# A change to a kernel

A Trainium2 kernel in raw Bass. Each change is traced through the code before it is run; then its result is given, and at the end why.

## The inputs

From the reference program:

~~~python
D_MODEL = 1024
BATCH = 1
SEQ = 512
DEPTH = 2
N_MIXERS = 2
MIX_WIDTH = D_MODEL
X_WIDTH = D_MODEL // 4
N_X_HEADS = 4
X_HEAD_DIM = X_WIDTH // N_X_HEADS
SEQ_MIX_WIDTH = MIX_WIDTH - X_WIDTH
LIN_HEAD_DIM = 128
N_LIN_HEADS = SEQ_MIX_WIDTH // LIN_HEAD_DIM
CONV_WIDTH = 4
CHUNK = 64
SB_HEAD_DIM = 64
N_SB_HEADS = SEQ_MIX_WIDTH // SB_HEAD_DIM
SB_BLOCK = 128
N_MEM = 256
D_FF = 4 * D_MODEL
EPS = 1e-6
N_A_LAYERS = (DEPTH + 1) // 2
N_B_LAYERS = DEPTH // 2
IN_A = 4 * SEQ_MIX_WIDTH + 2 * N_LIN_HEADS + X_WIDTH
IN_B = 3 * SEQ_MIX_WIDTH + X_WIDTH
DEPTH_2 = 1
HG_HEADS = 8
HG_DK = 128
HG_DV = D_MODEL // HG_HEADS
HG_KW = HG_HEADS * HG_DK
HG_VW = HG_HEADS * HG_DV
HG_CHUNK = 32
CONV_WIDTH_2 = D_MODEL
CONV_K = 31
IN_SIZES = (HG_KW, HG_KW, HG_VW, HG_VW, CONV_WIDTH_2, CONV_WIDTH_2, D_MODEL, D_MODEL)
IN_SPLITS = tuple(int(s) for s in np.cumsum(IN_SIZES)[:-1])
N_IN = sum(IN_SIZES)
PEER_HEADS = 8
PEER_NKEYS = 128
PEER_EXPERTS = PEER_NKEYS * PEER_NKEYS
def setup_inputs(seed=0):
    out = dict(first_inputs(seed))
    for name, value in second_inputs(seed + 1).items():
        if name != "x":
            out[name + "_2"] = value
    return out
def setup_inputs(seed=0):
    import zlib
    import numpy as np
    out = dict(_drawn_inputs(seed))
    spreads = {}
    factors = {'mem_norm': 3.521,
     'dt_bias_a': 8.0,
     'ada_b_2': 7.698,
     'norm1_g_2': 8.0,
     'lb_logits_2': 3.765,
     'hg_norm_g_2': 8.0,
     'conv_b_2': 64.0,
     'conv_ln_g_2': 64.0,
     'conv_ln_b_2': 64.0,
     'norm2_g_2': 40.023,
     'final_g_2': 7.812}
    for name, (base, spread) in spreads.items():
        noise = np.random.default_rng([zlib.crc32(name.encode()), seed]).standard_normal(out[name].shape)
        drawn = base * np.exp(spread * noise) if base else spread * noise
        out[name] = jnp.asarray(drawn.astype(out[name].dtype))
    for name, factor in factors.items():
        out[name] = (out[name] * factor).astype(out[name].dtype)
    return out
~~~

## The kernel

This version passes the check below. Parts that the changes do not touch are left out, as marked.

~~~python
from contextlib import ExitStack
import concourse.bass as bass
from concourse import mybir
F32 = mybir.dt.float32
F32R = mybir.dt.float32r
U32 = mybir.dt.uint32
ALU = mybir.AluOpType
ACT = mybir.ActivationFunctionType
AX_X = mybir.AxisListType.X
P = 128
SEQ = 512
D = 1024
DT = D // P
TT = SEQ // P
# ... lines 15 to 21 left out
LH = MW // P
HC = 32 + LH
# ... lines 24 to 66 left out
        self.sem, self.n, self.bank, self.use = sem, n, bank, use
# ... lines 68 to 70 left out
        self.slot, self.load, self.before = slot, load, before
        self.then, self.split, self.own, self.high, self.space = None, None, None, None, None
def build(nc, a, out):
    ctx = ExitStack()
    with ctx:
        def sb(name, shape, dt=F32):
            return ctx.enter_context(nc.sbuf_tensor(name, shape, dt))
        def sem(name):
            return ctx.enter_context(nc.semaphore(name))
        ring = sb("weight_ring", [P, RING, UNIT_K * UNIT_N])
        X = sb("residual", [P, DT, SEQ])
        with nc.sbuf_tensor("split_normed", [P, DT, SEQ], F32R) as split_H:
            pass
        H = sb("normed", [P, DT, SEQ])
        with nc.sbuf_tensor("split_branch", [P, DT, SEQ], F32R) as split_Y:
            pass
        Y = sb("branch", [P, DT, SEQ])
# ... lines 88 to 91 left out
        ident = sb("ident", [P, P])
# ... lines 93 to 95 left out
        causal = sb("causal", [P, P])
# ... lines 97 to 113 left out
        psum = [ctx.enter_context(nc.psum_tensor(f"bank{i}", [P, 512], F32)) for i in range(8)]
# ... lines 115 to 127 left out
        psum_full = sem("psum_full")
        bank_out = [sem(f"bank_read{i}") for i in range(8)]
# ... lines 130 to 139 left out
        def aux(bank):
            count["aux"] += 1
            uses[bank] += 1
            return Tile(psum_full, count["aux"], bank, uses[bank])
# ... lines 144 to 228 left out
        qkv_units, qkv_tiles = [], []
        cross = [{"sc": [[] for _ in range(XH)], "turn": [[] for _ in range(XH)], "out": []}]
        l2_sums = []
        def beside(i):
# ... lines 233 to 235 left out
                yield "scores", i // 3
            if i < 3 * XH and i % 3 == 2:
                yield "turn0", i // 3
# ... lines 239 to 244 stand in the diff
            if i % 2 == 0:
                qkv_units.append(unit(a["w_in_a"][i // 2]))
                follow(qkv_units[-1])
            qkv_tiles.append(half_tile(qkv_units[-1], i % 2, i % 4))
            if i == 1:
                head_turn = aux(7)
            for what, x in beside(i):
                if what == "scores":
                    cross[0]["sc"][x] += [aux(4), aux(6)]
                elif what in ("turn0", "turn1"):
                    cross[0]["turn"][x].append(aux(7 if what == "turn0" else 4))
                elif what == "out":
# ... lines 257 to 266 stand in the diff
        next_prep = [[None] * 4 for _ in range(GH)]
        def plan_prep(g, lv):
# ... lines 269 to 275 stand in the diff
                d["UX"].append([aux(2 * j + 1) for j in range(GH)] if lv else [])
                d["T"].append([aux(2 * j) for j in range(GH)] if 0 < lv < LEVELS - 1 else [])
            d["kturn"], d["vturn"], d["u"], d["w"] = [], [], [], []
# ... lines 279 to 478 left out
        q_f = region(0, LH)
        k_f = region(LH * SEQ, LH)
        v_f = region(2 * LH * SEQ, LH)
        gate_f = region(3 * LH * SEQ, LH)
        intra_f = region(4 * LH * SEQ, LH)
        kdec_f = region(5 * LH * SEQ, LH)
        memq_f = region(6 * LH * SEQ, XT)
        A_SMALL = (6 * LH + XT) * SEQ
        head_rows = arena[:, A_SMALL:A_SMALL + SEQ]
        beta6, gc6 = head_rows[0:LH], head_rows[HC - LH:HC]
        soft6, decay6 = arena[HC - LH:HC, A_SMALL + SEQ:A_SMALL + 2 * SEQ], Y[HC - LH:HC, 6, :]
# ... lines 490 to 498 stand in the diff
        prob_of = [x.rearrange("p a (b m) -> p (a b) m", m=NMEM) for x in (gate_f[:, 0:2, :], region(6 * LH * SEQ - 2 * SEQ, 2))]
        prob_t_of = [gate_f[:, 2:4, :], region(A_SMALL, 2)]
        l2_sq = [sqb[:, 0, :], sqb[:, 1, :], Y[:, 6, :]]
        l2_rstd = [rstd[:, 0, :], rstd[:, 1, :], Y[:, 7, :]]
        qkv = [region(0, 3 * LH)[:, i, :] for i in range(3 * LH)]
        beta_tok = tok[:, 0, :].rearrange("p (n h) -> p n h", h=LH)
        gc_tok = tok[:, 1, :].rearrange("p (n h) -> p n h", h=LH)
        bg_tok = tok[:, 2, :].rearrange("p (n h) -> p n h", h=LH)
        kdec_tok = tok[:, 3, :].rearrange("p (h n) -> p h n", n=TT)
        chunk_decay = tok[:, 4, :].rearrange("p (h n) -> p h n", n=TT)
# ... lines 509 to 518 left out
        def shifted_w(first, spare, turn=0):
# ... lines 520 to 642 left out
        hn_out = sem("head_norm_ready")
# ... lines 644 to 647 left out
        eg_ready = sem("decay_row_ready")
        dexp_ready = sem("decay_ready")
        qdec_ready = sem("decayed_query_ready")
# ... lines 651 to 693 left out
        key_ready = sem("hgrn_key_ready")
        s_keys = sem("keys_landed")
        held_landed = [sem(f"held_query_landed{i}") for i in range(3)]
# ... lines 697 to 702 stand in the diff
        soft_out = sem("gate_exp_ready")
        row_landed = [sem(f"row_landed{i}") for i in range(len(row_slots))]
        diag_ready = sem("diagonals_ready")
# ... lines 706 to 710 left out
        def full(eng, t):
            eng.wait_ge(t.sem, t.n)
        def have(eng, t):
            eng.wait_ge(bank_out[t.bank], t.use)
# ... lines 715 to 718 left out
        def free(pe, t):
            if t.use > 1:
                pe.wait_ge(bank_out[t.bank], t.use - 1)
# ... lines 722 to 728 left out
            def link(self, ins):
                self.eng.wait_ge(self.s, self.mark(ins))
            def wait(self, n):
                self.eng.wait_ge(self.s, n)
        def bc_mid(ap, n):
            return ap.unsqueeze(1).to_broadcast([ap.shape[0], n, ap.shape[1]])
        def bc_last(ap, n):
            return ap.unsqueeze(2).to_broadcast([ap.shape[0], ap.shape[1], n])
        def chunks(ap):
            return ap.rearrange("p (n c) -> p n c", c=P)
        def f32(ap):
            return ap.bitcast(F32)
        def blk(ap, n):
            return ap[:, n * P:(n + 1) * P]
# ... lines 743 to 763 left out
        def _(sp):
# ... lines 765 to 779 left out
            for i, s_ in enumerate(s_x):
                sp.dma_start(X[:, 4 * i:4 * i + 4, :], a["x"][:, 4 * i:4 * i + 4, :]).then_inc(s_, 16)
# ... lines 782 to 793 left out
            sp.dma_start(H[:, :, :], gates_dram[2 * DT:3 * DT].rearrange("k p n -> p k n")).then_inc(zg_back, 16)
# ... lines 795 to 823 left out
        def _(pool):
# ... lines 825 to 850 left out
            def low_half(u, h, w):
                hi, lo = [x.rearrange("p (k n) -> p k n", n=P) for x in w(u.split + h)]
                pool.wait_ge(high_ready, u.high + h + 1)
                pool.tensor_tensor(lo, raw(u)[:, :, h * P:(h + 1) * P], f32(hi), ALU.subtract).then_inc(split_ready, 1)
# ... lines 855 to 862 left out
            for g, d in enumerate(delta):
                L_t, B_t = L_g[g], B_g[g]
                for lv in range(LEVELS):
# ... lines 866 to 872 stand in the diff
                        else:
                            full(pool, d["X"][lv - 1][j])
                        pool.tensor_tensor(chunks(B_t[j]), chunks(L_t[j]), bc_mid(level_mask[:, lv, :], TT),
                                           ALU.mult).then_inc(lvl_ready, 1)
            def split_half(u, h, w, waits, at):
# ... lines 878 to 881 left out
                pool.tensor_tensor(hi, part, bc_mid(ones[:], DT), ALU.mult).then_inc(split_hi, 1)
                pool.wait_ge(split_hi, at)
                pool.tensor_tensor(lo, part, f32(hi), ALU.subtract).then_inc(split_ready, 1)
# ... lines 885 to 918 left out
            for h in range(HH):
                pool.wait_ge(cum_ready, h + 1)
                for lv in range(LEVELS):
# ... lines 922 to 929 left out
                    pool.tensor_tensor(dif[:, :, half:], b[:, :, half:], mid, ALU.subtract).then_inc(h_sub, 1)
                if h:
                    full(pool, hg[h - 1]["kturn"])
                pool.tensor_tensor(chunks(h_kdec), chunks(hb_f[:, h, :])[:, :, P - 1:P].to_broadcast([P, TT, P]),
                                   chunks(hb_f[:, h, :]), ALU.subtract).then_inc(h_sub, 1)
# ... lines 935 to 965 left out
        def _(pe):
            nrm = [0]
            def norm_sum(t, width=SEQ, sq=None):
# ... lines 969 to 971 left out
                for k in range(DT):
# ... lines 973 to 975 left out
                    if k == DT - 1:
                        m.then_inc(psum_full, 1)
# ... lines 978 to 980 left out
            def total_sum(t, sq, alone=1, width=SEQ):
# ... lines 982 to 990 left out
                m.then_inc(psum_full, 1)
# ... lines 992 to 1024 left out
            def turn(t, parts):
# ... lines 1026 to 1031 left out
                m.then_inc(psum_full, 1)
            def cross_scores(l, x):
                r = slice((x % 2) * XD, (x % 2) * XD + XD)
                for b in range(2):
# ... lines 1036 to 1041 left out
                    m.then_inc(psum_full, 1)
# ... lines 1043 to 1045 left out
            def cross_value(l, x):
# ... lines 1047 to 1053 left out
                m.then_inc(psum_full, 1)
# ... lines 1055 to 1063 left out
            def head_sums(tiles, base):
                for i, t in enumerate(tiles):
                    free(pe, t)
                    pe.wait_ge(hs_ready, base + i + 1)
                    pe.matmul(psum[t.bank][:], ones[:], sqb[:, i % 2, :], start=True, stop=True).then_inc(psum_full, 1)
# ... lines 1069 to 1160 left out
            for k in range(DT):
                normed(k)
                m = pe.matmul(psum[head_tile.bank][0:HC, :], block_of(head_unit, k, 0, HC), H[:, k, :], start=k == 0, stop=k == DT - 1)
# ... lines 1164 to 1166 left out
            def l2_group(x):
                for i in range(L2_GROUP * x, L2_GROUP * (x + 1)):
                    t = l2_sums[i]
# ... lines 1170 to 1175 stand in the diff
                have(pe, t)
            for i, t in enumerate(qkv_tiles):
                u = qkv_units[i // 2]
# ... lines 1179 to 1187 left out
                if i == 1:
                    pe.wait_ge(beta_ready, 1)
                    pe.wait_ge(gates_ready, 1)
                    turn(head_turn, [blk(head_rows[0:HC], n) for n in range(TT)])
                for what, x in beside(i):
# ... lines 1193 to 1227 stand in the diff
                        if not lv:
                            pe.wait_ge(unit_ready, g * GH + j + 1)
                            turn(t, [blk(U_t[j], n) for n in range(TT)])
# ... lines 1231 to 1233 left out
                        for n in range(TT):
                            m = pe.matmul(blk(psum[t.bank], n), blk(B_t[j], n), blk(T_t[j], n), start=True, stop=True)
                        m.then_inc(psum_full, 1)
# ... lines 1237 to 1239 left out
                    for j in range(GH):
# ... lines 1241 to 1245 left out
                        m.then_inc(psum_full, 1)
# ... lines 1247 to 1254 left out
                for j, h in enumerate(heads):
# ... lines 1256 to 1261 left out
                    m.then_inc(psum_full, 1)
# ... lines 1263 to 1267 left out
                    m.then_inc(psum_full, 1)
            for t in delta[0]["u"] + delta[0]["w"] + delta[1]["u"] + delta[1]["w"]:
                have(pe, t)
            pe.wait_ge(qdec_ready, LH)
            for n, st in enumerate(scan):
                for g in range(2):
                    if n:
# ... lines 1275 to 1277 left out
                        for j in range(GH):
                            h = g * GH + j
                            m = pe.matmul(blk(psum[t.bank], j), blk(k_f[:, h, :], n), state[:, h, :], start=True, stop=True)
                        m.then_inc(psum_full, 1)
                for g in range(2):
                    if n:
                        have(pe, st["ws"][g])
                    t = st["o"][g]
                    free(pe, t)
                    for j in range(GH):
                        h = g * GH + j
                        if n:
                            pe.matmul(blk(psum[t.bank], j), state[:, h, :], blk(q_f[:, h, :], n), start=True, stop=False)
                        m = pe.matmul(blk(psum[t.bank], j), blk(v_f[:, h, :], n), blk(intra_f[:, h, :], n), start=n == 0,
                                      stop=True)
                    m.then_inc(psum_full, 1)
                    if n < TT - 1:
                        t = st["sd"][g]
                        free(pe, t)
                        for j in range(GH):
                            h = g * GH + j
                            m = pe.matmul(blk(psum[t.bank], j), blk(kdec_f[:, h, :], n), blk(v_f[:, h, :], n), start=True,
                                          stop=True)
                        m.then_inc(psum_full, 1)
# ... lines 1302 to 1308 left out
            def token_factors():
# ... lines 1310 to 1313 left out
                m.then_inc(psum_full, 1)
# ... lines 1315 to 1328 left out
            def stick_scores(h):
                r = slice((h % 2) * SD, (h % 2) * SD + SD)
                for j in STICK_ORDER:
# ... lines 1332 to 1334 left out
                    pe.matmul(stick_score(t, j), blk(sk_f[r, h // 2, :], j), sq_f[r, h // 2, j * P:], start=j < TT - 1,
                              stop=True, skip_group_check=True).then_inc(psum_full, 1)
# ... lines 1337 to 1358 left out
            def stick_sums(h):
                sp_h, below_h = soft_f[:, TT * (h % 2):TT * (h % 2) + TT, :], below[h % 2]
                pe.wait_ge(below_ready, h + 1)
                for j in STICK_ORDER:
# ... lines 1363 to 1371 left out
                    m.then_inc(psum_full, 1)
            def stick_out(heads):
# ... lines 1374 to 1381 left out
                m.then_inc(psum_full, 1)
# ... lines 1383 to 1409 left out
            m.then_inc(psum_full, 1)
# ... lines 1411 to 1415 left out
            def hgrn_kv(h):
# ... lines 1417 to 1422 left out
                m.then_inc(psum_full, 1)
            def hgrn_out(h):
# ... lines 1425 to 1434 left out
                m.then_inc(psum_full, 1)
            for t in zq_tiles + zi_tiles:
                have(pe, t)
            def head_sum(h):
# ... lines 1439 to 1441 left out
                pe.matmul(psum[t.bank][:], ones[:], sqb[:, h % 2, :], start=True, stop=True).then_inc(psum_full, 1)
            pe.wait_ge(key_ready, DT)
            for h in range(HH):
# ... lines 1445 to 1458 left out
                m.then_inc(psum_full, 1)
                if h:
                    hgrn_kv(h - 1)
                for lv in range(LEVELS):
# ... lines 1463 to 1469 left out
                    m.then_inc(psum_full, 1)
# ... lines 1471 to 1601 left out
        def _(act):
# ... lines 1603 to 1607 left out
            def log_exp_table():
                act.preload_act_table_set("natural_log_exp_and_others")
# ... lines 1610 to 1619 left out
            def norm_factor(t, width=SEQ, scale=1.0 / D, i=0):
# ... lines 1621 to 1624 left out
                act.activation(rstd[:, i, 0:width], rstd[:, i, 0:width], ACT.Exp, scale=-0.5).then_inc(rstd_ready, 1)
            def head_scale(tiles, base, src, scale, ready=None, tail=None):
                def finish(i):
                    t = tiles[i]
                    full(act, t)
                    if i >= 2:
                        act.wait_ge(hn_out, base + i - 1)
# ... lines 1632 to 1634 left out
                    act.activation(rstd[:, i % 2, :], rstd[:, i % 2, :], ACT.Exp, scale=-0.5).then_inc(hr_ready, 1)
# ... lines 1636 to 1647 left out
            def take(t, dst, func=ACT.Copy, width=SEQ, rows=slice(0, P)):
                full(act, t)
                act.activation(dst, psum[t.bank][rows, 0:width], func).then_inc(bank_out[t.bank], 1)
# ... lines 1651 to 1659 left out
            def cross_step(l, what, x):
                if what == "scores":
                    if l == 0 and x == 1:
                        have(act, head_turn)
                        act.activation(tok[:, 2, :], tok[:, 1, :], ACT.Exp).then_inc(tok_exp, 1)
# ... lines 1665 to 1667 left out
            def high_half(u, h, w):
                hi, _ = [x.rearrange("p (k n) -> p k n", n=P) for x in w(u.split + h)]
# ... lines 1670 to 1688 left out
            def mlp(l):
                m = mlps[l]
                for k in range(DT):
                    residual(act, k)
                    act.activation(in_hi[:, k, :], X[:, k, :], ACT.Identity, scale=vcol("norm_pre_mlp", DT * l + k)).then_inc(
                        in_high, 1)
                    act.activation(Y[:, k, :], X[:, k, :], ACT.Square).then_inc(sq_ready, 1)
# ... lines 1696 to 1720 left out
            for k in range(DT):
                act.wait_ge(s_x[k // 4], 16)
                act.activation(H[:, k, :], X[:, k, :], ACT.Square).then_inc(sq_ready, 1)
# ... lines 1724 to 1735 left out
            act.activation(c_col[:], vec[:, c0:c0 + DT], ACT.Silu).then_inc(ada_ready, 1)
            for k in range(DT):
                act.wait_ge(norm_out, DT + k + 1)
                act.activation(high_in[0][k], H[:, k, :], ACT.Copy).then_inc(in_high, 1)
# ... lines 1740 to 1751 left out
            act.activation(rate6, rate6, ACT.Exp).then_inc(gates_act, 1)
# ... lines 1753 to 1755 left out
            def silu(i):
                t = qkv_tiles[i]
                act.wait_ge(conv_ready, i + 1)
                act.activation(qkv[i], psum[t.bank][:], ACT.Silu).then_inc(bank_out[t.bank], 1)
# ... lines 1760 to 1765 left out
            def l2_factors(x):
                log_exp_table()
                for i in range(L2_GROUP * x, L2_GROUP * (x + 1)):
                    t = l2_sums[i]
                    full(act, t)
                    if x:
                        act.wait_ge(hn_out, i - L2_GROUP + 1)
                    act.activation(l2_rstd[i % L2_GROUP], psum[t.bank][:], ACT.Ln, bias=eps[:, 0:1]).then_inc(
                        bank_out[t.bank], 1)
# ... lines 1775 to 1781 stand in the diff
                    column_high(i)
                    column_high(i + 1)
                    take_values(1)
                    column_high(i + 2)
                if i < 3 * LH:
                    pad = conv_pad[:, i % 4, CONV_A - 1:]
                    full(act, t)
                    if i >= 4:
                        act.wait_ge(conv_ready, i - 3)
                    act.activation(pad, psum[t.bank][:], ACT.Copy).then_inc(tap_copied, 1)
# ... lines 1792 to 1799 stand in the diff
                    column_high(i + 3)
                for what, x in beside(i + 1):
                    if what == "l2":
                        l2_squares(x)
                for what, x in beside(i):
# ... lines 1805 to 1827 stand in the diff
                    for j in range(GH):
                        take(d["X"][lv][j], X_t[j])
                    if g == 0 and lv % 2:
                        growth_exp(1, lv // 2)
                    elif g == 0:
                        decay_exp(1, lv // 2 - 1)
                    if lv < LEVELS - 1:
                        for j in range(GH):
                            take(d["T"][lv][j], T_t[j])
                for j in range(GH):
                    take(d["u"][j], v_f[:, g * GH + j, :])
                    if g == 0:
                        take(d["w"][j], k_f[:, j, :])
            full(act, delta[1]["w"][GH - 1])
            high_half(out_units[0][0], 0, column_w)
            high_half(out_units[0][0], 1, column_w)
            for n, st in enumerate(scan):
                for g in range(2):
                    t = st["o"][g]
# ... lines 1847 to 1852 stand in the diff
            def mixed_tail(i):
                if i < 0:
                    return
# ... lines 1856 to 1858 left out
            head_scale(o_sums, 2 * LH, q_f, 1.0 / P, tail=mixed_tail)
# ... lines 1860 to 1863 left out
            for k in range(DT):
                residual(act, k)
                act.activation(split_Y[:, k, :], X[:, k, :], ACT.Identity, scale=vcol("norm_pre_mix", DT + k)).then_inc(
                    in_high, 1)
                act.activation(H[:, k, :], X[:, k, :], ACT.Square).then_inc(sq_ready, 1)
            norm_factor(norms[2])
            for k in range(DT):
                act.activation(H[:, k, :], X[:, k, :], ACT.Identity, scale=vcol("norm_pre_mix", DT + k)).then_inc(norm_out, 1)
            act.wait_ge(lb_exp, 1)
            act.activation(lb[:], lb[:], ACT.Exp).then_inc(lb_exp, 1)
# ... lines 1874 to 1912 left out
            for h in range(SH):
# ... lines 1914 to 1918 left out
                for j, t in enumerate(stick[h]["sum"]):
# ... lines 1920 to 1922 left out
                    act.activation(attn_of[h % 3][j], stick_score(t, j),
                                   ACT.Exp).then_inc(bank_out[t.bank], 1)
# ... lines 1925 to 1954 left out
            norm_scale(ln_var, Y, lambda eng, k: eng.wait_ge(centered, k + 1))
# ... lines 1956 to 1972 left out
            def head_rms(h):
                t = hg[h]["sum"]
                full(act, t)
                if h >= 2:
                    act.wait_ge(hn_out, 3 * LH + h - 1)
# ... lines 1978 to 1980 left out
                act.activation(head_rstd[h % 2], head_rstd[h % 2], ACT.Exp, scale=-0.5).then_inc(hr_ready, 1)
# ... lines 1982 to 1984 left out
            for h in range(HH):
                e = hg[h]
                for lv in range(LEVELS):
                    act.wait_ge(h_sub, h * (LEVELS + 1) + lv + 1)
                    act.activation(h_dif[:, lv % 2, :], h_dif[:, lv % 2, :], ACT.Exp).then_inc(h_exp, 1)
# ... lines 1990 to 2001 left out
                act.activation(h_eb, hb_f[:, h, :], ACT.Exp).then_inc(h_tail, 1)
# ... lines 2003 to 2022 left out
            for k in range(DT):
                if k < DT - 1:
                    have(act, wo_tiles[k])
                    act.activation(H[:, k, :], X[:, k, :], ACT.Square).then_inc(sq_ready, 1)
                else:
                    act.wait_ge(block_ready, 1)
                    act.activation(H[:, k, first], X[:, k, first], ACT.Square).then_inc(sq_ready, 1)
# ... lines 2030 to 2137 left out
        def _(dve):
# ... lines 2139 to 2141 left out
            def take(t, dst, width=SEQ, rows=slice(0, P)):
                full(dve, t)
                dve.tensor_copy(dst, psum[t.bank][rows, 0:width]).then_inc(bank_out[t.bank], 1)
# ... lines 2145 to 2162 left out
            def add_branch(gain):
# ... lines 2164 to 2166 left out
                for k in range(DT + 1):
# ... lines 2168 to 2170 left out
                    if k:
                        ch.wait(marks[k - 1])
                        dve.tensor_tensor(X[:, k - 1, :], X[:, k - 1, :], Y[:, k - 1, :], ALU.add).then_inc(x_ready, 1)
            def mixed_low(l, k):
                at = MIX_ORDER.index(k)
                dve.wait_ge(in_high, IN_OUT[l] + at + 1)
                dve.tensor_tensor(low_in[k], mixed_in[k], f32(high_in[l][k]), ALU.subtract).then_inc(in_split, 1)
# ... lines 2178 to 2192 left out
            def add_branch_split(post, pre, hi, lo, base, sq=Y):
# ... lines 2194 to 2196 left out
                for k in range(DT + 1):
# ... lines 2198 to 2200 left out
                    if k:
                        dve.wait_ge(in_high, base + k)
                        dve.scalar_tensor_tensor(lo[:, k - 1, :], X[:, k - 1, :], pre(k - 1), f32(hi[:, k - 1, :]), ALU.mult,
                                                 ALU.subtract).then_inc(in_split, 1)
                    if k < DT:
                        ch.wait(marks[k])
                        dve.tensor_tensor(X[:, k, :], X[:, k, :], Y[:, k, :], ALU.add).then_inc(x_ready, 1)
# ... lines 2208 to 2210 left out
            def mlp(l):
# ... lines 2212 to 2214 left out
                def quarter(i, first, last):
                    for j in range(QT + 1):
# ... lines 2217 to 2223 left out
                        if j:
                            dve.wait_ge(hid_high, i * QT + (FT * l + j))
                            dve.tensor_tensor(hid_lo[:, j - 1, :], sqb[:, (j - 1) % 2, :], f32(hid_hi[:, j - 1, :]),
                                              ALU.subtract).then_inc(up_ready, 1)
                    for k, t in enumerate(m["down_tiles"]):
                        dve.wait_ge(t.sem, i * 16 + t.n)
                        if first:
                            dve.tensor_copy(Y[:, k, :], psum[t.bank][:]).then_inc(bank_out[t.bank], 1)
                        else:
                            dve.tensor_tensor(Y[:, k, :], Y[:, k, :], psum[t.bank][:], ALU.add).then_inc(bank_out[t.bank], 1)
# ... lines 2234 to 2267 left out
            dve.memset(head_rows, 0.0).then_inc(rows_ready, 1)
# ... lines 2269 to 2280 left out
            dve.tensor_scalar(decay6, psum[head_tile.bank][HC - LH:HC, :], dt6, 0.0, ALU.add, ALU.max).then_inc(
# ... lines 2282 to 2293 left out
            for k in range(DT):
                dve.wait_ge(in_high, k + 1)
                dve.tensor_tensor(split_H[:, k, :], H[:, k, :], f32(high_in[0][k]), ALU.subtract).then_inc(in_split, 1)
            def token_heads():
# ... lines 2298 to 2300 left out
                dve.tensor_copy(gc_tok, turned[:, :, HC - LH:HC]).then_inc(bank_out[head_turn.bank], 1)
# ... lines 2302 to 2315 left out
                        m.then_inc(conv_ready, 1)
            def l2_scale(x):
                for i in range(L2_GROUP * x, L2_GROUP * (x + 1)):
# ... lines 2319 to 2324 stand in the diff
                    sum_modulation(layer_ada[done_ada])
                    done_ada += 1
                if i == 2:
                    token_heads()
                elif i == 5:
                    token_decay()
                if i < 3 * LH:
                    convolve_in(i)
                for what, x in beside(i):
# ... lines 2334 to 2379 stand in the diff
                    dve.tensor_tensor(chunks(U_t[j]), eye, chunks(B_t[j]), ALU.subtract).then_inc(unit_ready, 1)
                for lv in range(1, LEVELS):
                    for j in range(GH):
                        t = d["UX"][lv][j]
                        full(dve, t)
                        dve.tensor_tensor(U_t[j], U_t[j], psum[t.bank][:], ALU.subtract).then_inc(bank_out[t.bank], 1)
                    if g == 0 and lv % 2:
                        if lv > 1:
                            beta_products(1, lv // 2 - 1)
# ... lines 2389 to 2406 left out
            for n, st in enumerate(scan):
                for g in range(2):
                    if n:
# ... lines 2410 to 2412 left out
                        dve.tensor_tensor(v, v, psum[t.bank][:, 0:GH * P].rearrange("p (h e) -> p h e", e=P),
                                          ALU.subtract).then_inc(bank_out[t.bank], 1)
                if n < TT - 1:
                    for g in range(2):
                        t = st["sd"][g]
                        full(dve, t)
                        for j in range(GH):
                            h = g * GH + j
                            if n:
                                m = dve.scalar_tensor_tensor(state[:, h, :], state[:, h, :], chunk_decay[:, h, n:n + 1],
                                                             blk(psum[t.bank], j), ALU.mult, ALU.add)
                            else:
                                m = dve.tensor_copy(state[:, h, :], blk(psum[t.bank], j))
                        m.then_inc(bank_out[t.bank], 1)
            for k in range(MT, DT):
                mixed_low(0, k)
            for h in range(LH):
                dve.wait_ge(hr_ready, 2 * LH + h + 1)
# ... lines 2431 to 2436 stand in the diff
            for h in range(LH - 2, LH):
                mixed_low(0, h)
            for k in range(1, DT - 1):
# ... lines 2440 to 2448 left out
            dve.tensor_tensor(lb[:, 0, :], vec[:, l0:l0 + DT], lb[:, 0, :], ALU.subtract).then_inc(lb_exp, 1)
# ... lines 2450 to 2534 left out
            for k in range(DT + 1):
# ... lines 2536 to 2540 left out
                if k:
                    dve.wait_ge(in_high, IN_WIDE + k)
                    dve.scalar_tensor_tensor(wide_lo[:, k - 1, :], sqb[:, (k - 1) % 2, :], ada[:, 0, k - 1:k],
                                             f32(split_H[:, k - 1, :]), ALU.add, ALU.subtract).then_inc(in_split, 1)
# ... lines 2545 to 2576 left out
            for k in range(DT):
                dve.tensor_tensor(Y[:, k, :], Y[:, k, :], rstd[:, 1, :], ALU.subtract).then_inc(centered, 1)
# ... lines 2579 to 2587 left out
            for k in range(DT):
                dve.tensor_tensor(Y[:, k, :], Y[:, k, :], rstd[:, 0, :], ALU.mult).then_inc(scaled, 1)
# ... lines 2590 to 2600 left out
            def mix(h):
# ... lines 2602 to 2604 left out
                dve.scalar_tensor_tensor(hq_f[:, h, :], hq_f[:, h, :], vcol("hg_norm_g_2", h), head_rstd[h % 2], ALU.mult,
                                         ALU.mult).then_inc(hn_out, 1)
                dve.wait_ge(hn_out, 3 * LH + h + 1)
                dve.tensor_tensor(hq_f[:, h, :], hq_f[:, h, :], H[:, h, :], ALU.mult).then_inc(mix_ready, 1)
            def mixed_rest(h):
                dve.wait_ge(in_high, IN_MIXED + h + 1)
                dve.tensor_tensor(mixed_lo[:, h, :], hq_f[:, h, :], f32(split_H[:, h, :]), ALU.subtract).then_inc(in_split, 1)
# ... lines 2612 to 2822 left out
            for i in range(NGRP):
                for j in range(GROUP):
                    r = GROUP * i + j
                    row = row_slots[slot_of[r]][:, 0:D]
# ... lines 2827 to 2881 left out
~~~

## The check

Each version is built for the chip and then run in the instruction-level simulator with its race detector on. The run must end, and the outputs must be finite and agree with the reference within bounds. A version can fail by a data race, a semaphore race, a deadlock, NaN or inf, wrong values, a read of memory that it has not written, or a refusal by the build. The simulator fills memory that was never written with NaN and refuses most reads of bytes that still belong to an earlier tile.

## Change 1, to the kernel above

~~~diff
--- before.py
+++ after.py
@@ -239,6 +239,16 @@
                 yield "turn1", i // 3
             if i >= L2_FROM and (i - L2_FROM) % 2 == 0 and (i - L2_FROM) // 2 < 2 * LH // L2_GROUP:
                 yield "l2", (i - L2_FROM) // 2
+        GH = 3
+        GB, KK, QK, BB = range(4)
+        FIRST_PREP = 4 * LH - 4
+        FIRST_AT = {FIRST_PREP: [(0, GB, 4)], FIRST_PREP + 1: [(0, KK, 6), (0, QK, 7), (1, GB, 4)],
+                    FIRST_PREP + 2: [(0, BB, 6), (1, KK, 7), (1, QK, 4)], FIRST_PREP + 3: [(2, GB, 6), (1, BB, 7)],
+                    FIRST_PREP + 4: [(2, KK, 4), (2, BB, 6), (2, QK, 7)]}
+        first_prep = [[None] * 4 for _ in range(GH)]
+        def plan_first(i):
+            for j, x, bank in FIRST_AT.get(i, ()):
+                first_prep[j][x] = aux(bank)
         for i in range(4 * LH):
             if i == 2 * LH:
                 plan_memory(1, True)
@@ -257,10 +267,10 @@
                     cross[0]["out"].append(aux(7))
                 else:
                     l2_sums += [aux(b) for b in (4, 6, 7)]
+            plan_first(i)
+        plan_first(4 * LH)
         close_ada()
         split_units(qkv_units, True)
-        GH = 3
-        GB, KK, QK, BB = range(4)
         PREP_AT = {1: [(0, GB)], 2: [(0, KK), (0, QK)], 3: [(0, BB), (1, GB)], 4: [(1, KK), (1, QK)], 5: [(1, BB), (2, GB)],
                    6: [(2, KK), (2, QK)], LEVELS: [(2, BB)]}
         delta = []
@@ -269,7 +279,7 @@
             for j, x in PREP_AT.get(lv, ()) if g == 0 else ():
                 next_prep[j][x] = aux(6 + x % 2)
         for g in range(LH // GH):
-            d = {"prep": next_prep if g else [[aux(4 * (j % 2) + b) for b in range(4)] for j in range(GH)], "X": [], "UX": [], "T": []}
+            d = {"prep": next_prep if g else first_prep, "X": [], "UX": [], "T": []}
             for lv in range(LEVELS):
                 d["X"].append([aux(2 * j) for j in range(GH)])
                 plan_prep(g, lv)
@@ -490,9 +500,10 @@
         dt6, rate6 = [small6[HC - LH:HC, i:i + 1] for i in range(2)]
         spare = region(A_SMALL + 2 * SEQ, 8)
         pool512 = [Y[:, i, :] for i in range(8)] + [spare[:, i, :] for i in range(8)]
-        L_0, B_0, T_0, U_0, X_0 = [[pool512[5 * j + i] for j in range(GH)] for i in range(5)]
-        L_1, U_1, growth_1 = [H[:, j, :] for j in range(GH)], [H[:, GH + j, :] for j in range(GH)], [H[:, 6 + j % 2, :] for j in range(GH)]
-        L_g, B_g, T_g, U_g, X_g, growth_g = (L_0, L_1), (B_0, X_0), (T_0, T_0), (U_0, U_1), (X_0, B_0), (T_0, growth_1)
+        L_1, B_0, T_0, U_1, X_0 = [[pool512[5 * j + i] for j in range(GH)] for i in range(5)]
+        L_0, U_0 = [H[:, j, :] for j in range(GH)], [H[:, GH + j, :] for j in range(GH)]
+        L_g, B_g, T_g, U_g, X_g = (L_0, L_1), (B_0, X_0), (T_0, T_0), (U_0, U_1), (X_0, B_0)
+        growth = [H[:, 6 + h % 2, :] for h in range(LH)]
         state = Y[:, 0:2, :].rearrange("p a (h e) -> p (a h) e", e=P)
         conv_pad = Y[:, :, :].rearrange("p a n -> p (a n)")[:, 0:4 * (SEQ + CONV_A - 1)].rearrange(
             "p (i n) -> p i n", i=4)
@@ -697,6 +708,7 @@
         block_ready = sem("first_block_ready")
         scaled_ready = sem("query_input_scaled")
         id_ready = sem("expert_ids_ready")
+        gate_late = sem("late_gates_ready")
         first_ready = sem("first_expert_ids_ready")
         first_gates = sem("first_gates_ready")
         soft_in = sem("gate_logits_ready")
@@ -866,7 +878,9 @@
                     for j in range(GH):
                         if lv == 0:
                             have(pool, d["prep"][j][BB])
-                            if g:
+                            if g == 0:
+                                full(pool, qkv_tiles[-1])
+                            else:
                                 full(pool, delta[0]["UX"][LEVELS - 1][j])
                         elif lv == 1:
                             pool.wait_ge(unit_ready, g * GH + j + 1)
@@ -1170,6 +1184,24 @@
                     free(pe, t)
                     pe.wait_ge(hs_ready, i + 1)
                     pe.matmul(psum[t.bank][:], ones[:], l2_sq[i % L2_GROUP], start=True, stop=True).then_inc(psum_full, 1)
+            def prepare(g, j, x):
+                h = g * GH + j
+                t = delta[g]["prep"][j][x]
+                free(pe, t)
+                if x in (GB, BB):
+                    row = HC - LH + h if x == GB else h
+                    pe.matmul(psum[t.bank][:], ident[:, row:row + 1].to_broadcast([P, P]), head_rows, start=True,
+                              stop=True).then_inc(psum_full, 1)
+                else:
+                    if g == 0 and j == 0:
+                        pe.wait_ge(hn_out, 2 * LH)
+                    rhs = k_f if x == KK else q_f
+                    for n in range(TT):
+                        m = pe.matmul(blk(psum[t.bank], n), blk(k_f[:, h, :], n), blk(rhs[:, h, :], n), start=True, stop=True)
+                    m.then_inc(psum_full, 1)
+            def prepare_first(i):
+                for j, x, _ in FIRST_AT.get(i, ()):
+                    prepare(0, j, x)
             for t in memq_tiles[0]:
                 have(pe, t)
             for t in key_tiles[0] + value_tiles[0]:
@@ -1193,35 +1225,17 @@
                     cross_step(0, what, x)
                     if what == "l2":
                         l2_group(x)
+                prepare_first(i)
+            prepare_first(4 * LH)
             for t in qkv_tiles:
                 have(pe, t)
             have(pe, head_turn)
-            def prepare(g, j, x):
-                h = g * GH + j
-                t = delta[g]["prep"][j][x]
-                free(pe, t)
-                if x in (GB, BB):
-                    row = HC - LH + h if x == GB else h
-                    pe.matmul(psum[t.bank][:], ident[:, row:row + 1].to_broadcast([P, P]), head_rows, start=True,
-                              stop=True).then_inc(psum_full, 1)
-                else:
-                    rhs = k_f if x == KK else q_f
-                    for n in range(TT):
-                        m = pe.matmul(blk(psum[t.bank], n), blk(k_f[:, h, :], n), blk(rhs[:, h, :], n), start=True, stop=True)
-                    m.then_inc(psum_full, 1)
             def prepare_next(g, lv):
                 for j, x in PREP_AT.get(lv, ()) if g == 0 else ():
                     prepare(1, j, x)
             for g, d in enumerate(delta):
                 heads = range(g * GH, (g + 1) * GH)
                 L_t, B_t, T_t, U_t, X_t = L_g[g], B_g[g], T_g[g], U_g[g], X_g[g]
-                if g == 0:
-                    for j in range(GH):
-                        prepare(g, j, GB)
-                        if j == 0:
-                            pe.wait_ge(hn_out, 2 * LH)
-                        for x in (KK, QK, BB):
-                            prepare(g, j, x)
                 for lv in range(LEVELS):
                     for j in range(GH):
                         t = d["X"][lv][j]
@@ -1775,7 +1789,20 @@
                 for i in range(L2_GROUP * x, L2_GROUP * (x + 1)):
                     have(act, l2_sums[i])
                     act.activation(l2_rstd[i % L2_GROUP], l2_rstd[i % L2_GROUP], ACT.Exp, scale=-0.5).then_inc(hr_ready, 1)
+            def growth_exp(g, j):
+                gb = delta[g]["prep"][j][GB]
+                full(act, gb)
+                h = g * GH + j
+                if h >= 2:
+                    act.wait_ge(qdec_ready, h - 1)
+                act.activation(growth[h], psum[gb.bank][:], ACT.Exp).then_inc(eg_ready, 1)
+            def decay_exp(g, j):
+                have(act, delta[g]["prep"][j][GB])
+                act.activation(kdec_tok[:, g * GH + j, :], kdec_tok[:, g * GH + j, :], ACT.Exp)
+                act.activation(U_g[g][j], U_g[g][j], ACT.Exp).then_inc(dexp_ready, 1)
             for i, t in enumerate(qkv_tiles):
+                if i > FIRST_PREP and i < 4 * LH - 1:
+                    decay_exp(0, i - FIRST_PREP - 1)
                 if i == 2 * LH:
                     silu(i - 1)
                     take_keys(1)
@@ -1792,8 +1819,10 @@
                     act.wait_ge(tap_copied, i + 1)
                     act.activation(psum[t.bank][:], psum[t.bank][:], ACT.Copy,
                                    scale=vcol("conv_w_a", (CONV_A - 1) * 3 * LH + i)).then_inc(tap_ready, 1)
+                elif i < FIRST_PREP:
+                    take(t, gate_f[:, i - 3 * LH, :], ACT.Silu)
                 else:
-                    take(t, gate_f[:, i - 3 * LH, :], ACT.Silu)
+                    take(t, gate_f[:, i - 3 * LH, :])
                 if 1 <= i <= 3 * LH and i != 2 * LH:
                     silu(i - 1)
                 if i + 3 < 4 * LH and not 2 * LH <= i + 3 < 2 * LH + 3:
@@ -1805,23 +1834,12 @@
                     cross_step(0, what, x)
                     if what == "l2":
                         l2_factors(x)
-            log_exp_table()
-            def growth_exp(g, j):
-                gb = delta[g]["prep"][j][GB]
-                full(act, gb)
-                if g and j == 2:
-                    act.wait_ge(qdec_ready, GH + 1)
-                act.activation(growth_g[g][j], psum[gb.bank][:], ACT.Exp).then_inc(eg_ready, 1)
-            def decay_exp(g, j):
-                have(act, delta[g]["prep"][j][GB])
-                act.activation(kdec_tok[:, g * GH + j, :], kdec_tok[:, g * GH + j, :], ACT.Exp)
-                act.activation(U_g[g][j], U_g[g][j], ACT.Exp).then_inc(dexp_ready, 1)
+                if i in (FIRST_PREP, FIRST_PREP + 1):
+                    growth_exp(0, i - FIRST_PREP)
+            growth_exp(0, 2)
+            decay_exp(0, 2)
             for g, d in enumerate(delta):
                 T_t, X_t = T_g[g], X_g[g]
-                if g == 0:
-                    for j in range(GH):
-                        growth_exp(g, j)
-                        decay_exp(g, j)
                 for j in range(GH):
                     take(d["X"][0][j], T_t[j])
                 for lv in range(1, LEVELS):
@@ -1847,6 +1865,9 @@
                     full(act, t)
                     act.activation(q_f[:, g * GH:(g + 1) * GH, n * P:(n + 1) * P], psum[t.bank][:, 0:GH * P].rearrange(
                         "p (h c) -> p h c", c=P), ACT.Copy).then_inc(bank_out[t.bank], 1)
+                gate = gate_f[:, FIRST_PREP - 3 * LH + n, :]
+                act.activation(gate, gate, ACT.Silu).then_inc(gate_late, 1)
+            log_exp_table()
             for t in scan[TT - 1]["o"]:
                 have(act, t)
             high_half(out_units[0][1], 0, column_w)
@@ -2319,6 +2340,34 @@
                     dve.wait_ge(hr_ready, i + 1)
                     dve.scalar_tensor_tensor(qkv[i], qkv[i], P ** -0.5 if i < LH else 1.0, l2_rstd[i % L2_GROUP], ALU.mult,
                                              ALU.mult).then_inc(hn_out, 1)
+            def log_decay(g, j):
+                h = g * GH + j
+                gb = delta[g]["prep"][j][GB]
+                dve.wait_ge(eg_ready, h + 1)
+                for n in range(TT):
+                    dve.tensor_scalar(blk(U_g[g][j], n), blk(psum[gb.bank], n), gc_tok[:, n, h:h + 1], 0.0, ALU.subtract, ALU.min)
+                dve.tensor_tensor(kdec_tok[:, h, :], psum[gb.bank][:, P - 1::P], gc_tok[:, :, h],
+                                  ALU.subtract).then_inc(bank_out[gb.bank], 1)
+                dve.tensor_copy(chunk_decay[:, h, :], growth[h][:, P - 1::P])
+            def decay_query(g, j):
+                h = g * GH + j
+                full(dve, delta[g]["prep"][j][QK])
+                dve.tensor_tensor(q_f[:, h, :], q_f[:, h, :], growth[h], ALU.mult).then_inc(qdec_ready, 1)
+            def decay_products(g, j):
+                h = g * GH + j
+                gb, kk, qk, bb = delta[g]["prep"][j]
+                decay = U_g[g][j]
+                decay_query(g, j)
+                dve.wait_ge(dexp_ready, h + 1)
+                ch.link(dve.tensor_tensor(chunks(decay), chunks(decay), bc_mid(causal[:], TT), ALU.mult))
+                dve.tensor_tensor(intra_f[:, h, :], psum[qk.bank][:], decay, ALU.mult).then_inc(bank_out[qk.bank], 1)
+                full(dve, kk)
+                dve.tensor_tensor(L_g[g][j], psum[kk.bank][:], decay, ALU.mult).then_inc(bank_out[kk.bank], 1)
+            def beta_products(g, j):
+                kk, bb = delta[g]["prep"][j][KK], delta[g]["prep"][j][BB]
+                have(dve, kk)
+                full(dve, bb)
+                dve.tensor_tensor(L_g[g][j], L_g[g][j], psum[bb.bank][:], ALU.mult).then_inc(bank_out[bb.bank], 1)
             done_ada = 1
             for i in range(4 * LH):
                 while done_ada < len(layer_ada) and layer_ada[done_ada].u < qkv_units[i // 2].u + 2:
@@ -2334,46 +2383,23 @@
                     cross_step(0, what, x)
                     if what == "l2":
                         l2_scale(x)
+                if i == FIRST_PREP:
+                    log_decay(0, 0)
+                elif i == FIRST_PREP + 1:
+                    decay_products(0, 0)
+                    log_decay(0, 1)
+                elif i == FIRST_PREP + 2:
+                    beta_products(0, 0)
+                    decay_products(0, 1)
+                elif i == FIRST_PREP + 3:
+                    beta_products(0, 1)
+                    log_decay(0, 2)
             keep_modulation(0)
-            def log_decay(g, j):
-                h = g * GH + j
-                gb = delta[g]["prep"][j][GB]
-                dve.wait_ge(eg_ready, h + 1)
-                for n in range(TT):
-                    dve.tensor_scalar(blk(U_g[g][j], n), blk(psum[gb.bank], n), gc_tok[:, n, h:h + 1], 0.0, ALU.subtract, ALU.min)
-                dve.tensor_tensor(kdec_tok[:, h, :], psum[gb.bank][:, P - 1::P], gc_tok[:, :, h],
-                                  ALU.subtract).then_inc(bank_out[gb.bank], 1)
-                dve.tensor_copy(chunk_decay[:, h, :], growth_g[g][j][:, P - 1::P])
-                if g == 0:
-                    decay_query(g, j)
-            def decay_query(g, j):
-                h = g * GH + j
-                full(dve, delta[g]["prep"][j][QK])
-                dve.tensor_tensor(q_f[:, h, :], q_f[:, h, :], growth_g[g][j], ALU.mult).then_inc(qdec_ready, 1)
-            def decay_products(g, j):
-                h = g * GH + j
-                gb, kk, qk, bb = delta[g]["prep"][j]
-                decay = U_g[g][j]
-                if g:
-                    decay_query(g, j)
-                dve.wait_ge(dexp_ready, h + 1)
-                ch.link(dve.tensor_tensor(chunks(decay), chunks(decay), bc_mid(causal[:], TT), ALU.mult))
-                dve.tensor_tensor(intra_f[:, h, :], psum[qk.bank][:], decay, ALU.mult).then_inc(bank_out[qk.bank], 1)
-                full(dve, kk)
-                dve.tensor_tensor(L_g[g][j], psum[kk.bank][:], decay, ALU.mult).then_inc(bank_out[kk.bank], 1)
-            def beta_products(g, j):
-                kk, bb = delta[g]["prep"][j][KK], delta[g]["prep"][j][BB]
-                have(dve, kk)
-                full(dve, bb)
-                dve.tensor_tensor(L_g[g][j], L_g[g][j], psum[bb.bank][:], ALU.mult).then_inc(bank_out[bb.bank], 1)
+            decay_products(0, 2)
+            beta_products(0, 2)
             for g, d in enumerate(delta):
                 heads = range(g * GH, (g + 1) * GH)
                 L_t, B_t, U_t = L_g[g], B_g[g], U_g[g]
-                if g == 0:
-                    for j in range(GH):
-                        log_decay(g, j)
-                        decay_products(g, j)
-                        beta_products(g, j)
                 eye = bc_mid(ident[:], TT)
                 for j in range(GH):
                     dve.wait_ge(lvl_ready, (g * LEVELS) * GH + j + 1)
@@ -2431,6 +2457,8 @@
                 dve.scalar_tensor_tensor(q_f[:, h, :], q_f[:, h, :], vcol("onorm_a", 0), rstd[:, h % 2, :], ALU.mult,
                                          ALU.mult).then_inc(hn_out, 1)
                 dve.wait_ge(hn_out, 2 * LH + h + 1)
+                if h >= FIRST_PREP - 3 * LH:
+                    dve.wait_ge(gate_late, h - (FIRST_PREP - 3 * LH) + 1)
                 dve.tensor_tensor(H[:, h, :], q_f[:, h, :], gate_f[:, h, :], ALU.mult).then_inc(mix_ready, 1)
                 if h >= 2:
                     mixed_low(0, h - 2)
~~~

### Trace

1. The diff, hunk by hunk.
- Plan: adds `FIRST_PREP`, `FIRST_AT` and `first_prep`. With LH = 6, FIRST_PREP = 20. Twelve `aux` tiles go on banks 4, 6 and 7, nine inside the projection loop and three right after it; `d["prep"]` for g 0 becomes `first_prep`.
- Buffers: L_0 and U_0 become H[0..2] and H[3..5]. L_1 and U_1 take the old `pool512` places. `growth[h]` is H[6 + h % 2].
- New semaphore `gate_late`.
- Pool: at level 0, g 0 adds `full(pool, qkv_tiles[-1])`.
- PE: `prepare` moves up, with `prepare_first(i)` after `beside(i)`; the `hn_out` wait moves inside.
- ACT: growth and decay exponentials enter the loop; gates 20 to 23 are copied raw, and Silu runs in the scan, followed by `log_exp_table()`.
- DVE: the products enter the loop at i = 20 to 23 and finish after it; the final gate product waits on `gate_late`.

2. Plan order against PE order. The plan calls `plan_first(i)` after the `beside(i)` tiles, and PE calls `prepare_first(i)` at the same place; both end with index 24. Both walk `FIRST_AT` in the same order, so the `psum_full` numbers match. `close_ada()` now follows these tiles; its body is left out, and so is any `aux` call in it.

3. Banks by use.
- Bank 4: GB0 (20), GB1 (21), QK1 (22), KK2 (24).
- Bank 6: KK0 (21), BB0 (22), GB2 (23), BB2 (24).
- Bank 7: QK0 (21), KK1 (22), BB1 (23), QK2 (24).

Projection tiles use `i % 4`, so banks 0 to 3. No bank is shared with them.

4. Is there a cycle?
- i = 20: PE makes GB0. ACT `growth_exp(0, 0)` raises `eg_ready` to 1. DVE `log_decay(0, 0)` then frees bank 4.
- i = 21: PE makes KK0 (after `hn_out` 12), QK0 and GB1. ACT `decay_exp(0, 0)` gives `dexp_ready` 1 before its copy of tile 21, then growth 1. DVE frees banks 7 and 6, then bank 4 through `log_decay(0, 1)`.
- i = 22: PE makes BB0, KK1 and QK1, all freed. ACT gives `dexp_ready` 2. DVE runs beta 0 and products 1.
- i = 23: PE makes GB2 after BB0's release and BB1 after KK1's. DVE runs beta 1, then `log_decay(0, 2)`, which waits for `eg_ready` 3.
- After the loop ACT makes `growth_exp(0, 2)`, waiting for `qdec_ready` 1, already given at i = 21. DVE frees bank 6, PE's step 24 can finish, ACT gives `dexp_ready` 3, and DVE does the last products.

No wait points backward. The `hn_out` wait needs the last `l2_scale`; `L2_FROM` is left out, so its exact place cannot be shown. Removal of the old table switch fits a last l2 group before tile 20.

5. PSUM overlap between ACT and DVE on a GB bank. `log_decay` waits `eg_ready` h + 1, which comes from the ACT read of that bank. The PE write is covered by `full` in `growth_exp`. GB0's only release is the `kdec_tok` instruction, after the four U writes. Reads and writes of one bank are serial, as the Trainium skill's PSUM page requires of two engines.

6. Same-engine dependencies. `decay_exp` waits `have(GB)`, whose increment completes after the U_0 writes on DVE. The masked decay product uses `ch.link`. `intra_f` and L only read it. `beta_products` reads L after `have(dve, kk)`, the increment of the L write. `chunk_decay` and `decay_query` read growth made before `eg_ready`. These close.

7. Reuse of the two growth slots. h = 2 reuses H[6], last read by the h = 0 `chunk_decay` copy and `decay_query`; the copy precedes the query on DVE, a strict FIFO. The wait is `qdec_ready >= h - 1 = 1`. For h = 3, 4, 5 the waits are 2, 3, 4, each naming the query of head h - 2. DVE issues queries in head order for g 0. The group 1 schedule is partly left out; `growth_exp` of h = 5 needs the fourth query, that of h = 3.

8. Do H[6], H[7], L_0 and U_0 collide with projection input? `split_H` is opened and closed just before `H`, with the same shape, so the two names appear to share bytes. DVE fills `split_H` with the low part of the normed input, and PE reads that in some projection matmuls. `growth_exp(0, 0)` writes H[6] after tile 20, ordered only by GB0, while tiles 21 to 23 are still to come. If those tiles multiply the low part, this is a race and tile 21 reads exponentials. Their matmuls are in lines left out.

9. Evidence on step 8. `column_high(i + 3)` continues up to tile 23, but an F32R product needs a rounded weight even in a single high pass, so this does not show a low-input pass for gates. The added `full(pool, qkv_tiles[-1])` guards a group 0 write: B_0[0] and B_0[1] are Y[1] and Y[6], and B_0[2] is spare[3]. That guard would make sense if `spare` fed tile 23. L_0 and U_0 formerly had members in `spare` and now avoid it. For H, the layout is coherent if only the high input feeds the gate tiles from 18 on. The printed lines do not decide it; the danger stays open.

10. Y at these times. `conv_pad` covers Y[0] to a little past Y[3] and is last used by tile 17. l2 uses Y[6] and Y[7] up to the last group. B_0 writes wait for tile 23 and for BB0. `hn_out` 12 stands before KK0, so l2 reads of Y[6] and Y[7] are over. L_1 in Y[0], Y[5] and spare[2] is written in group 0's levels, after the loop; T, B, X and U_1 use other members. `state` over Y[0:2] is written after the scan's first `sd`, which PE issues after the delta work that consumed L_1.

11. Later H users. The final `H[:, h, :]` products come after the scan, long after L_0, U_0 and growth are dead. L_0's last reader is PE's `u` matmul; U_0's last are PE's `u` and `w` matmuls in group 0.

12. Deferred gates. Raw copies go to `gate_f[:, 2..5]`; ACT later applies Silu at n = 0..3 to the same four. Head 2 waits for `gate_late` 1 and head 5 for 4: `h - 2 + 1`. `prob_of` and `prob_t_of` alias gate columns 0 to 3, but layer 0's cross work ends before tile 18 writes. The copy and the late Silu are separated by many ACT instructions and by waits on PE work that follows `have(pe, t)` of every projection tile, so the raw data has landed. The table is put back by `log_exp_table()` after the last Silu.

13. Operands. H slices are [128, 512] F32 on ACT, DVE and Pool, and Pool reads no PSUM. `growth[h][:, P - 1::P]` gives four columns, matching `chunk_decay[:, h, :]`. `head_rows` and `ident` for GB and BB exist from the start of the loop.

14. Forecast. Banks, counts, growth reuse and late gates all close on printed waits. The riskiest new access is ACT's write of H[6] after tile 20, ordered by `full(act, gb)` alone; it is safe only if the gate tiles no longer read `split_H`. The guard placed for the spare region and none for H suggests that is so. A pass is the likelier result, with a data race on H as the main alternative.

Verdict before the run: it passes the check (chance of passing: 62 in 100).

### Result

The version failed with a data race.

~~~text
RaceCondition: Single-core race (core 0)
WRITE(normed) without proper synchronization with prior op READ(split_normed) which is PE instruction #705, but this WRITE is only synchronized with PE instructions through #693.
Prior Instruction I-4752 :  PE Matmult out=[dt.float32@bank1_set:[[512, 128], [1, 512]]] in=[dt.float32r@split_normed_set+1536:[[4096, 128], [1, 512]], dt.float32r@split_arena_set+20864:[[24960, 128], [1, 128]]] start_tensor_calc=False stop_tensor_calc=False tile_size=(128, 128) tile_position=(0, 0) 
Current Instruction I-19222 : DVE TensorScalarPtr wait:S[decay_row_ready]>=1 out=[dt.float32@normed_set+1536:[[4096, 128], [1, 128]]] in=[dt.float32@bank4_set:[[512, 128], [1, 128]], dt.float32@token_scalars_set+24:[[144, 128], [1, 1]], 0] op0=AluOpType.subtract reverse0=False op1=AluOpType.min reverse1=False apply_transpose=False is_tensor_scalar_addr=False is_scalar_tensor_tensor=False is_tensor_tensor_scan=False negate_second_output=False 
  Fil
~~~

## Trying a fix

Step 8's overlap is real: tile 21 (`bank1`) reads `split_normed+1536` at PE #705; DVE's `log_decay(0, 0)` writes `U_0[0]`, H[3], ordered only through #693. Early U, L and growth need Y. Heads 0 and 1's `intra_f` likely shares projection input, so those writes must wait too.

~~~diff
--- before.py
+++ after.py
@@ -501,8 +501,9 @@
         spare = region(A_SMALL + 2 * SEQ, 8)
         pool512 = [Y[:, i, :] for i in range(8)] + [spare[:, i, :] for i in range(8)]
-        L_1, B_0, T_0, U_1, X_0 = [[pool512[5 * j + i] for j in range(GH)] for i in range(5)]
-        L_0, U_0 = [H[:, j, :] for j in range(GH)], [H[:, GH + j, :] for j in range(GH)]
+        L_0, B_0, T_0, U_0, X_0 = [[pool512[5 * j + i] for j in range(GH)] for i in range(5)]
+        U_0[1], X_0[0] = X_0[0], U_0[1]
+        L_1, U_1 = [H[:, j, :] for j in range(GH)], [H[:, GH + j, :] for j in range(GH)]
         L_g, B_g, T_g, U_g, X_g = (L_0, L_1), (B_0, X_0), (T_0, T_0), (U_0, U_1), (X_0, B_0)
-        growth = [H[:, 6 + h % 2, :] for h in range(LH)]
+        growth = T_0[0:2] + [H[:, 6 + h % 2, :] for h in range(2, LH)]
         state = Y[:, 0:2, :].rearrange("p a (h e) -> p (a h) e", e=P)
         conv_pad = Y[:, :, :].rearrange("p a n -> p (a n)")[:, 0:4 * (SEQ + CONV_A - 1)].rearrange(
@@ -2361,7 +2362,10 @@
                 dve.wait_ge(dexp_ready, h + 1)
                 ch.link(dve.tensor_tensor(chunks(decay), chunks(decay), bc_mid(causal[:], TT), ALU.mult))
-                dve.tensor_tensor(intra_f[:, h, :], psum[qk.bank][:], decay, ALU.mult).then_inc(bank_out[qk.bank], 1)
                 full(dve, kk)
                 dve.tensor_tensor(L_g[g][j], psum[kk.bank][:], decay, ALU.mult).then_inc(bank_out[kk.bank], 1)
+                if h < 2:
+                    have(dve, kk)
+                dve.tensor_tensor(decay if h < 2 else intra_f[:, h, :], psum[qk.bank][:], decay, ALU.mult).then_inc(
+                    bank_out[qk.bank], 1)
             def beta_products(g, j):
                 kk, bb = delta[g]["prep"][j][KK], delta[g]["prep"][j][BB]
@@ -2396,4 +2400,8 @@
                     log_decay(0, 2)
             keep_modulation(0)
+            full(dve, qkv_tiles[-1])
+            for j in range(2):
+                have(dve, delta[0]["prep"][j][QK])
+                dve.tensor_copy(intra_f[:, j, :], U_g[0][j])
             decay_products(0, 2)
             beta_products(0, 2)
~~~

Heads 0 and 1 now use Y[3], Y[4], Y[0], Y[5], Y[2] and Y[7]; head 2's spare and H writes follow GB2, issued after tile 23. Intra products stay in U_0 until `full(dve, qkv_tiles[-1])`, then are copied before level 0 replaces U_0. Bank counts are unchanged. The main risk is a left-out user of Y[4] or Y[5], or another early access hidden by the first race. Chance of passing: 70 in 100.

The patched version failed with a data race.

~~~text
RaceCondition: Single-core race (core 0)
WRITE(branch) without proper synchronization with prior op READ(branch) which is PE instruction #786, but this WRITE is only synchronized with PE instructions through #761.
Prior Instruction I-4847 :  PE Matmult wait:S[modulation_block_summed]>=14 out=[dt.float32@bank5_set+26:[[512, 128], [1, 1]]] in=[dt.float32@ones_set:[[128, 128], [1, 1]], dt.float32@branch_set+2816:[[4096, 128], [1, 128]]] start_tensor_calc=True stop_tensor_calc=True tile_size=(128, 128) tile_position=(0, 0)  update:S[half_unit_done]++1
Current Instruction I-19256 : DVE TensorTensor wait:S[psum_full]>=41 out=[dt.float32@branch_set+2560:[[4096, 128], [1, 512]]] in=[dt.float32@bank7_set:[[512, 128], [1, 512]], dt.float32@branch_set+2048:[[4096, 128], [1, 512]]] op=AluOpType.mult  update:S[bank_read7]++1
~~~

### A second try, on top of the first

The first fault is gone: DVE's head 0 writes no longer race with `split_normed`, but the place given to `L_0[1]` was wrong. The write at `branch+2560` with `bank7` and Y[4] is the KK1 product of `decay_products(0, 1)`, so its output is Y[5]. PE #786 reads `branch+2816`, 128 columns inside Y[5], for the modulation sums, and the write is ordered only through #761. Output column 26 suggests block 13 of two columns, likely in the second of two 256-column buffers that fill Y[5]. `L_0[1]` needs a row free at that time. Y[6], the third l2 square, is finished once `hn_out` reaches 12. `B_0[1]` can take Y[5]: Pool writes it only after `full(pool, qkv_tiles[-1])` and the release of BB1, which PE makes in step 23.

~~~diff
--- before.py
+++ after.py
@@ -503,4 +503,5 @@
         L_0, B_0, T_0, U_0, X_0 = [[pool512[5 * j + i] for j in range(GH)] for i in range(5)]
         U_0[1], X_0[0] = X_0[0], U_0[1]
+        L_0[1], B_0[1] = B_0[1], L_0[1]
         L_1, U_1 = [H[:, j, :] for j in range(GH)], [H[:, GH + j, :] for j in range(GH)]
         L_g, B_g, T_g, U_g, X_g = (L_0, L_1), (B_0, X_0), (T_0, T_0), (U_0, U_1), (X_0, B_0)
~~~

The early rows become Y[0], Y[2], Y[3], Y[4], Y[6] and Y[7], with Y[5] left to the modulation sums until the last tile. Y[6] is written after KK1, hence after PE's wait for `hn_out` 12. `B_0[1]` follows BB1, which comes after every printed place in the loop for those sums. The swap changes no count or size. What remains is a fault in later lines that neither run reached, such as the late gates. Chance of passing: 77 in 100.

The patched version passed the check.

The run confirms that both reported races are gone, and it was not made on a chip. The patch cures the faults. Deferring two `intra_f` writes rests on a guess at left-out lines, was not tested alone, may add order and costs two copies. The last forecast's "every printed place in the loop for those sums" shows no order: `sum_modulation` is DVE's line, and PE's lines for those sums are left out. The two-buffer reading of Y[5] is also a guess.

## Why change 1 failed

Work that reuses an input's bytes must wait for the last read of that input, and the wait before DVE's write of `U_0[0]`, `eg_ready` 1, leads back only to GB0, which PE makes before tile 21. The Trainium skill's page "Trainium Architecture — The Big Picture" says the engines run in parallel and synchronize only through semaphores, so a chip could be harmed too. Before the change, group 0 used Y and `spare`, and PE prepared it only after `have(pe, t)` on every projection tile. Scratch rows follow the same rule as inputs.

The trace in hindsight. Step 8 found the shared bytes and the right window, then followed only the `growth` write to H[6]. The `U_g[g][j]` write of `log_decay(0, 0)`, just after it, was never tested; step 6 looked at its order only among ACT and DVE.

Step 9 discounted the low-part read by guessing the intent of `full(pool, qkv_tiles[-1])`. That wait covers Pool's `B_0` writes and nothing DVE or ACT does in the loop. Printed code spoke for the read: DVE fills all eight slices of `split_H` and raises `in_split`, `split_units(qkv_units, True)` takes all of `qkv_units`, and `column_high(i + 3)` prepares split weights up to tile 23. None of these lines decides it, as step 9 says; the message does. Step 14 turned the guess into a pass, and it named ACT's write of H[6] as the riskiest access without weighing other writes in the loop that no wait holds until tile 23 is done, such as `U_0` in H[3] and H[4] by DVE and ACT, and `L_0` in H[0] and H[1] from `decay_products`. No step asked whether the early `intra_f` writes share bytes with the projection input.

Step 10 listed the users of Y without the modulation sums, although `sum_modulation(layer_ada[done_ada])` stands in the same loop; the first try then put `L_0[1]` on their row. Step 12 partly rested on "many ACT instructions", which is distance and not a wait; the waits that it also names do hold.

The H[6] and H[7] growth writes in the loop have the same fault, likely (not run alone). In the patched version the first growth in H belongs to head 2, and it follows GB2, which PE makes after tile 23.

To carry over. When work is moved into a loop that still consumes an input, list every new write into any buffer that shares that input's bytes, and find for each the wait that follows the last read. A guard on another engine orders these writes only where a chain of semaphores leads from it to them. Do the same for the scratch rows to which a repair moves them.
